# A change to a kernel

A Trainium2 kernel in Tile. Each change is traced through the code before it is run; then its result is given, and at the end why.

## The inputs

From the reference program:

~~~python
D_MODEL = 1024
BATCH = 1
SEQ = 512
DEPTH = 1
CTX_LEN = 256
GRID_W = 64
N_HEADS = 8
HEAD_DIM = 64
V_DIM = 2 * HEAD_DIM
QK_WIDTH = N_HEADS * 2 * HEAD_DIM
ATTN_WIDTH = N_HEADS * V_DIM
POOL_WINDOWS = (2, 4, 8, 16)
POOL_GROUPS = len(POOL_WINDOWS)
POOL_GROUP_DIM = 128
POOL_WIDTH = POOL_GROUPS * POOL_GROUP_DIM
N_BRANCH = 2
D_FF = 2816
ROPE_BASE = 10000.0
ROPE_AXIS_DIM = HEAD_DIM // 2
Q_BLOCK = 128
N_MOD = 9
EPS = 1e-6
Q_OFF = 0
K_OFF = Q_OFF + QK_WIDTH
V_OFF = K_OFF + QK_WIDTH
P_OFF = V_OFF + ATTN_WIDTH
G_OFF = P_OFF + POOL_WIDTH
IN_COLS = G_OFF + N_BRANCH * D_MODEL
kernel_name = "hybrid_diffattn_pool_macaron_dit"
_drawn_inputs = setup_inputs
def setup_inputs(seed: int = 0) -> dict:
    key = jax.random.key(seed)
    ks = jax.random.split(key, 21)
    def nrm(k, shape, s):
        return jax.random.normal(k, shape, jnp.float32) * s
    return {
        "x": nrm(ks[0], (BATCH, SEQ, D_MODEL), 1.0),
        "c": nrm(ks[1], (BATCH, D_MODEL), 1.0),
        "ctx": nrm(ks[2], (BATCH, CTX_LEN, D_MODEL), 1.0),
        "c_ctx": nrm(ks[3], (D_MODEL,), 1.0),
        "w_mod": nrm(ks[4], (DEPTH, D_MODEL, N_MOD * D_MODEL), 0.5 * D_MODEL ** -0.5),
        "b_mod": nrm(ks[5], (DEPTH, N_MOD * D_MODEL), 0.01),
        "g_norm": 1.0 + nrm(ks[6], (DEPTH, 3, D_MODEL), 0.02),
        "w_ffn_gu": nrm(ks[7], (DEPTH, 2, D_MODEL, 2 * D_FF), D_MODEL ** -0.5),
        "w_ffn_down": nrm(ks[8], (DEPTH, 2, D_FF, D_MODEL), D_FF ** -0.5),
        "w_in": nrm(ks[9], (DEPTH, D_MODEL, IN_COLS), D_MODEL ** -0.5),
        "lambda_q1": nrm(ks[10], (DEPTH, HEAD_DIM), 0.1),
        "lambda_k1": nrm(ks[11], (DEPTH, HEAD_DIM), 0.1),
        "lambda_q2": nrm(ks[12], (DEPTH, HEAD_DIM), 0.1),
        "lambda_k2": nrm(ks[13], (DEPTH, HEAD_DIM), 0.1),
        "g_subln": 1.0 + nrm(ks[14], (DEPTH, V_DIM), 0.02),
        "w_pool": nrm(ks[15], (DEPTH, POOL_GROUPS, POOL_GROUP_DIM, POOL_GROUP_DIM), POOL_GROUP_DIM ** -0.5),
        "pool_scale": 1.0 + nrm(ks[16], (DEPTH, POOL_WIDTH), 0.02),
        "w_branch_attn": nrm(ks[17], (DEPTH, ATTN_WIDTH, D_MODEL), ATTN_WIDTH ** -0.5),
        "w_branch_pool": nrm(ks[18], (DEPTH, POOL_WIDTH, D_MODEL), POOL_WIDTH ** -0.5),
        "w_out": nrm(ks[19], (DEPTH, D_MODEL, D_MODEL), D_MODEL ** -0.5),
        "g_final": 1.0 + nrm(ks[20], (D_MODEL,), 0.02),
    }
def setup_inputs(seed=0):
    import zlib
    import numpy as np
    out = dict(_drawn_inputs(seed))
    spreads = {}
    factors = {'b_mod': 5.408,
     'g_norm': 8.0,
     'lambda_q1': 200.0,
     'lambda_k1': 2.924,
     'lambda_q2': 50.704,
     'lambda_k2': 26.168,
     'g_subln': 200.0,
     'pool_scale': 69.341,
     'g_final': 27.467}
    for name, (base, spread) in spreads.items():
        noise = np.random.default_rng([zlib.crc32(name.encode()), seed]).standard_normal(out[name].shape)
        drawn = base * np.exp(spread * noise) if base else spread * noise
        out[name] = jnp.asarray(drawn.astype(out[name].dtype))
    for name, factor in factors.items():
        out[name] = (out[name] * factor).astype(out[name].dtype)
    return out
~~~

## The kernel

This version passes the check below.

~~~python
from collections import deque
from contextlib import ExitStack
import numpy as np
import concourse.bass as bass
import concourse.tile as tile
from concourse import mybir
from concourse._compat import with_exitstack
F32 = mybir.dt.float32
F32R = mybir.dt.float32r
AF = mybir.ActivationFunctionType
ALU = mybir.AluOpType
AX = mybir.AxisListType
PSUM = bass.MemoryType.PSUM
P = 128
D = 1024
KT = D // P
SEQ = 512
CTX = 256
KEYS = SEQ + CTX
FF = 2816
NJ = FF // P
HEADS = 8
WINDOWS = (2, 4, 8, 16)
GRID_W = 64
EPS = 1e-6
OUT_SCALE = 0.8
CHUNKS = (4, 4, 4, 4, 2, 4)
PARTS = 4
FILL_0, FILL_A, FILL_B = 3.9, 2.6, 2.6
Q_COL, K_COL, V_COL, U_COL, G_COL = 0, 1024, 2048, 3072, 3584
V_W = U_COL - V_COL
def shape_constants():
    t = np.arange(SEQ)
    row, col = t // GRID_W, t % GRID_W
    half = 16
    freqs = np.float32(10000.0) ** (-np.arange(half, dtype=np.float32) / np.float32(half))
    cs = np.zeros((2, P, SEQ), np.float32)
    for d in range(P):
        pos = row if (d % 64) < 32 else col
        ang = pos.astype(np.float32) * freqs[d % 16]
        cs[0, d] = np.cos(ang)
        cs[1, d] = np.sin(ang) * np.float32(-1.0 if d % 32 < 16 else 1.0)
    edge = np.zeros((len(WINDOWS), 16), np.float32)
    for g, w in enumerate(WINDOWS):
        lo = np.clip(t - w // 2, 0, SEQ)
        hi = np.clip(t + w - w // 2, 0, SEQ)
        r = np.float32(w) / (hi - lo).astype(np.float32)
        edge[g] = np.concatenate([r[:8], r[-8:]])
    edge = np.ascontiguousarray(np.broadcast_to(edge, (P,) + edge.shape))
    return {"rope": np.ascontiguousarray(cs.transpose(1, 0, 2)), "edge": edge,
            "ident": np.eye(P, dtype=np.float32)}
class Filler:
    def __init__(self):
        self.queue = deque()
        self.debt = 0.0
    def add(self, gen):
        self.queue.append(gen)
    def run(self, us):
        us += self.debt
        while us > 0 and self.queue:
            try:
                us -= next(self.queue[0])
            except StopIteration:
                self.queue.popleft()
        self.debt = us if self.queue else 0.0
    def finish(self, gen):
        while gen in self.queue:
            for _ in self.queue[0]:
                pass
            self.queue.popleft()
        self.debt = 0.0
@with_exitstack
def tile_layer(ctx: ExitStack, tc: tile.TileContext, a: dict, out: bass.AP):
    nc = tc.nc
    pool = lambda name, stack=ctx, **kw: stack.enter_context(
        tc.tile_pool(name=name, reuse_waits="tile", **kw))
    cst = pool("cst", bufs=1)
    wts = pool("wts", bufs=4)
    tmp = pool("tmp", bufs=8)
    hp = pool("hp", bufs=1)
    xo = pool("xo", bufs=1)
    dr = ctx.enter_context(tc.tile_pool(name="dr", bufs=1, space=bass.MemoryType.DRAM))
    LAT, CX = 0, 1
    def f32(ap):
        return ap.bitcast(F32)
    def scratch(n=512):
        t = tmp.tile([P, 512], F32, name="tmp")
        return t[:, 0:n]
    def split(hi, lo, src, lo_engine=None):
        nc.scalar.activation(out=hi, in_=src, func=AF.Copy)
        (lo_engine or nc.vector).tensor_tensor(out=lo, in0=src, in1=f32(hi), op=ALU.subtract)
    def weights(src, lo_engine=None):
        _, k, n = src.shape
        raw = wts.tile([P, 1024], F32, name="w_raw", bufs=3)
        hi = wts.tile([P, 1024], F32R, name="w_hi")
        lo = wts.tile([P, 1024], F32R, name="w_lo")
        v = lambda t: t[:, 0:k * n].rearrange("p (k n) -> p k n", n=n)
        nc.sync.dma_start(out=v(raw), in_=src)
        split(hi[:, 0:k * n], lo[:, 0:k * n], raw[:, 0:k * n], lo_engine)
        return v(hi), v(lo)
    def mm3(outs, wh, wl, acts, start, stop):
        for o, (ah, al) in zip(outs, acts):
            nc.tensor.matmul(out=o, lhsT=wh, rhs=ah, start=start, stop=False)
            nc.tensor.matmul(out=o, lhsT=wh, rhs=al, start=False, stop=False)
        for o, (ah, al) in zip(outs, acts):
            nc.tensor.matmul(out=o, lhsT=wl, rhs=ah, start=False, stop=stop)
        return sum(o.shape[-1] for o in outs) * 3 / 2400.0
    ident = cst.tile([P, P], F32, name="ident")
    c_col, bm_col, gn_col, gf_col, pscale_col, sub_col, NV = 0, 16, 88, 112, 120, 124, 125
    vecs = cst.tile([P, NV], F32, name="vecs")
    nc.sync.dma_start(out=vecs, in_=a["vecs"])
    vec = lambda c: vecs[:, c:c + 1]
    ones = cst.tile([P, P], F32, name="ones")
    nc.vector.memset(ones, 1.0)
    mean_w = cst.tile([P, P], F32, name="mean_w")
    nc.vector.memset(mean_w, 1.0 / D)
    eps = cst.tile([P, 1], F32, name="eps")
    nc.vector.memset(eps, EPS)
    eps_o = cst.tile([P, 1], F32, name="eps_o")
    nc.vector.memset(eps_o, EPS * 2.0 ** -16)
    cond = cst.tile([P, KT, 32], F32, name="cond")
    nc.vector.memset(cond, 0.0)
    dummy = cst.tile([P, 1], F32, name="dummy")
    psum_stack = ExitStack()
    psum = {"ring": pool("ps_a", psum_stack, bufs=7, space=PSUM)}
    ps_m = pool("ps_m", psum_stack, bufs=1, space=PSUM)
    def bank(n=512):
        t = psum["ring"].tile([P, 512], F32, name="ps")
        return t[:, 0:n]
    def table(func, after):
        nc.scalar.activation(out=dummy, in_=after[:, 0:1], func=func, scale=0.0, bias=eps)
    table(AF.Silu, eps)
    for s in range(2):
        nc.scalar.activation(out=cond[:, :, s], in_=vecs[:, c_col + 8 * s:c_col + 8 * s + 8], func=AF.Silu)
    gsub = cst.tile([P, 1], F32, name="gsub")
    nc.vector.tensor_scalar(out=gsub, in0=vec(sub_col), scalar1=OUT_SCALE * 2.0 ** -8, scalar2=None, op0=ALU.mult)
    edge = cst.tile([P, 4, 16], F32, name="edge")
    nlam = cst.tile([P, 1], F32, name="nlam")
    def lambdas():
        lrow = scratch(256).rearrange("p (a b) -> p a b", b=64)
        nc.sync.dma_start(out=lrow, in_=a["lams"].broadcast_to([P, 4, 64]))
        lp = scratch(128).rearrange("p (a b) -> p a b", b=64)
        nc.vector.tensor_tensor(out=lp, in0=lrow[:, 0::2, :], in1=lrow[:, 1::2, :], op=ALU.mult)
        ls = cst.tile([P, 2], F32, name="ls")
        nc.vector.tensor_reduce(out=ls, in_=lp, axis=AX.X, op=ALU.add)
        nc.scalar.activation(out=ls, in_=ls, func=AF.Exp)
        nc.vector.tensor_tensor(out=nlam, in0=ls[:, 1:2], in1=ls[:, 0:1], op=ALU.subtract)
        nc.vector.tensor_scalar(out=nlam, in0=nlam, scalar1=-0.2, scalar2=None, op0=ALU.add)
    mods = cst.tile([P, 72, 2], F32, name="mods")
    half = cst.tile([P, 48], F32, name="half")
    nc.vector.memset(half, 0.0)
    nc.vector.memset(half[:, 16:32], 1.0)
    class StartMods:
        def __init__(self, part):
            self.part, self.tiles = part, {}
        def load(self, kt):
            wm = sw.tile([P, 2, 4, W0], F32, name="wm")
            nc.sync.dma_start(out=wm, in_=a["wm0"][self.part][:, kt:kt + 2].rearrange("p k h (l w) -> p k (h l) w", w=W0))
            for q in range(2):
                self.tiles[kt + q] = wm[:, q]
        def step(self, kt):
            if kt == 0:
                self.acc = ps_m.tile([P, 512], F32, name="acc")
            for j in range(4):
                nc.tensor.matmul(out=self.acc[32 * j:32 * j + 32, 0:W0], lhsT=cond[:, kt, :],
                                 rhs=self.tiles[kt][:, j, :], start=(kt == 0), stop=(kt == KT - 1))
        def finish(self):
            row = scratch(W0)
            nc.vector.tensor_copy(out=row, in_=self.acc[:, 0:W0])
            tp = bank(P)
            nc.tensor.transpose(out=tp, in_=row, identity=ident)
            b0 = 2 * self.part
            nc.vector.tensor_tensor(
                out=mods[:, 0:2 * KT].rearrange("p (h b) s -> p h b s", h=2)[:, :, b0:b0 + 2, :],
                in0=tp.rearrange("p (h l c) -> p h l c", h=2, l=2)[:, :, :, 0:2],
                in1=vecs[:, bm_col:bm_col + 2 * KT].rearrange("p (h b) -> p h b", h=2)[:, :, b0:b0 + 2]
                .unsqueeze(3).broadcast_to([P, 2, 2, 2]), op=ALU.add)
    class Mod:
        def __init__(self, i, pool_, streams, after=None):
            self.i, self.pool, self.streams, self.after = i, pool_, streams, after
        def step(self, kt):
            if kt % 2 == 0:
                self.wm = self.pool.tile([P, 2, D], F32, name="wm")
                if self.after is not None:
                    nc.gpsimd.tensor_copy(out=self.wm[:, 0, 0:1], in_=self.after)
                nc.gpsimd.dma_start(out=self.wm, in_=a["wm"][self.i - 2, kt // 2])
            if kt == 0:
                self.acc = [self.pool.tile([P, D], F32, name="macc", bufs=3) for _ in self.streams]
            for s, acc in zip(self.streams, self.acc):
                wm, c = self.wm[:, kt % 2], cond[:, kt, s:s + 1]
                if kt:
                    nc.vector.scalar_tensor_tensor(out=acc, in0=wm, scalar=c, in1=acc, op0=ALU.mult, op1=ALU.add)
                else:
                    nc.vector.tensor_scalar(out=acc, in0=wm, scalar1=c, scalar2=None, op0=ALU.mult)
        def total(self):
            n, w = len(self.streams), D // 4
            ps = ps_m.tile([P, 512], F32, name="acc")[:, 0:w]
            for j in range(4):
                for s in range(n):
                    nc.tensor.matmul(out=ps[32 * j:32 * j + 32, :], lhsT=half[:, 16 - 16 * s:48 - 16 * s],
                                     rhs=self.acc[s][:, j * w:(j + 1) * w], start=(s == 0), stop=(s == n - 1))
            self.row = scratch(w)
            nc.scalar.activation(out=self.row, in_=ps, func=AF.Copy)
        def finish(self):
            n = len(self.streams)
            tp = bank(8 * n)
            for c in range(2):
                nc.tensor.matmul(out=tp[:, 4 * n * c:4 * n * (c + 1)], lhsT=self.row[:, c * P:(c + 1) * P],
                                 rhs=ident[:, 0::32 // n], start=True, stop=True)
            b = 8 * self.i
            nc.vector.tensor_tensor(
                out=mods[:, b:b + 8, 0:n].rearrange("p (l c) s -> p l c s", c=2),
                in0=tp.rearrange("p (c l s) -> p l c s", c=2, s=n),
                in1=vecs[:, bm_col + b:bm_col + b + 8].rearrange("p (l c) -> p l c", c=2).unsqueeze(3)
                .broadcast_to([P, 4, 2, n]), op=ALU.add)
    def mod(i, kt, s):
        return mods[:, 8 * i + kt, s:s + 1]
    def scale_vec(i, norm, kts=range(KT), ns=2):
        n = len(kts)
        t = mods[:, 8 * i + kts[0]:8 * i + kts[0] + n, 0:ns]
        g = vecs[:, gn_col + 8 * norm + kts[0]:gn_col + 8 * norm + kts[0] + n]
        nc.vector.scalar_tensor_tensor(out=t, in0=t, scalar=1.0, in1=g.unsqueeze(2).broadcast_to([P, n, ns]),
                                       op0=ALU.add, op1=ALU.mult)
    def gate_vec(i, ns=2):
        t = mods[:, 8 * i:8 * i + 8, 0:ns]
        nc.vector.tensor_scalar(out=t, in0=t, scalar1=0.5, scalar2=None, op0=ALU.mult)
    def square_acc(acc, x, first):
        if first:
            nc.scalar.activation(out=acc, in_=x, func=AF.Square)
        else:
            sq = scratch(x.shape[-1])
            nc.scalar.activation(out=sq, in_=x, func=AF.Square)
            nc.vector.tensor_tensor(out=acc, in0=acc, in1=sq, op=ALU.add)
    def spread(cols):
        n = cols.shape[-1]
        o = bank(n * P)
        for t in range(n):
            nc.tensor.transpose(out=o[:, t * P:(t + 1) * P], in_=cols[:, t:t + 1].broadcast_to([P, P]), identity=ident)
        return o
    def norm_rows(acc):
        n = acc.shape[-1]
        m = bank(n)
        nc.tensor.matmul(out=m, lhsT=mean_w, rhs=acc, start=True, stop=True)
        r = scratch(n)
        nc.scalar.activation(out=r, in_=m, func=AF.Sqrt, bias=eps)
        nc.vector.reciprocal(out=r, in_=r)
        return r
    def norm_apply(x, r, scale, shift, hi, lo, use_pool):
        t = scratch(x.shape[-1])
        nc.vector.scalar_tensor_tensor(out=t, in0=x, scalar=scale, in1=r, op0=ALU.mult, op1=ALU.mult)
        if use_pool:
            nc.scalar.activation(out=t, in_=t, func=AF.Identity, bias=shift)
            split(hi, lo, t, nc.gpsimd)
        else:
            nc.scalar.activation(out=hi, in_=t, func=AF.Identity, bias=shift)
            nc.vector.scalar_tensor_tensor(out=lo, in0=t, scalar=shift, in1=f32(hi), op0=ALU.add, op1=ALU.subtract)
    class Norm:
        def __init__(self, acc, xs, x0, s, scale_i, shift_i, h):
            self.acc, self.xs, self.x0, self.s, self.scale_i, self.shift_i, self.h = acc, xs, x0, s, scale_i, shift_i, h
        def stats(self):
            self.r = norm_rows(self.acc)
        def apply(self, kts, use_pool=True):
            x0, n, s = self.x0, self.acc.shape[-1], self.s
            for kt in kts:
                norm_apply(self.xs[kt][:, x0:x0 + n], self.r, mod(self.scale_i, kt, s), mod(self.shift_i, kt, s),
                           self.h[kt][:, 0, x0:x0 + n], self.h[kt][:, 1, x0:x0 + n], use_pool)
        def inserts(self, first):
            r = {first: self.stats}
            later = KT - 1 - first
            for q in range(later):
                kts = range(KT * q // later, KT * (q + 1) // later)
                r[first + 1 + q] = lambda kts=kts: self.apply(kts)
            return r
    hl = [hp.tile([P, 2, SEQ], F32R, name=f"hl{k}") for k in range(KT)]
    def stream_tile():
        t = xo.tile([P, KT, SEQ], F32, name="xo")
        return t, [t[:, k, :] for k in range(KT)]
    xl_all, xl = stream_tile()
    hctx_stack = ExitStack()
    hcp = pool("hcp", hctx_stack, bufs=1, side="right")
    HCW = CTX + 8
    hc_new = lambda: [hcp.tile([P, 2, HCW], F32R, name=f"hc{k}")[:, :, 0:CTX] for k in range(KT)]
    hc = hc_new()
    def h_act(h, kt, t0, t1):
        return h[kt][:, 0, t0:t1], h[kt][:, 1, t0:t1]
    class Hidden:
        def __init__(self, w_gu, j, apool, streams):
            self.w_gu, self.j, self.apool, self.streams = w_gu, j, apool, streams
            self.w = [None, None]
            self.ps = [None, None]
        def prepare(self, part):
            self.w[part] = weights(self.w_gu[part * NJ + self.j, 0])
        def products(self, part, kts, which=None):
            if self.w[part] is None:
                self.prepare(part)
            if self.ps[part] is None:
                self.ps[part] = [bank(n) for _, _, n in self.streams]
            wh, wl = self.w[part]
            idx = range(len(self.streams)) if which is None else which
            us = 0
            for kt in kts:
                us += mm3([self.ps[part][i] for i in idx], wh[:, kt, :], wl[:, kt, :],
                          [h_act(self.streams[i][0], kt, self.streams[i][1], self.streams[i][1] + self.streams[i][2])
                           for i in idx], kt == 0, kt == KT - 1)
            return us
        def close(self):
            total = sum(n for _, _, n in self.streams)
            self.hi = self.apool.tile([P, total], F32R, name="act_hi")
            self.lo = self.apool.tile([P, total], F32R, name="act_lo")
            off = 0
            for i, (_, _, n) in enumerate(self.streams):
                g = scratch(n)
                nc.scalar.activation(out=g, in_=self.ps[0][i], func=AF.Silu)
                nc.vector.tensor_tensor(out=g, in0=g, in1=self.ps[1][i], op=ALU.mult)
                split(self.hi[:, off:off + n], self.lo[:, off:off + n], g)
                off += n
            return self
        def all(self, between=None):
            self.products(0, range(KT))
            if between:
                between()
            self.products(1, range(KT))
            return self.close()
    no_after = lambda *_: None
    def ffn_down(w_down, j0, acts, spans, after=no_after, held=None, lo_engine=None):
        n = len(acts)
        held = {} if held is None else held
        for i in range(KT):
            i0 = i - i % 2
            if i0 not in held:
                held[i0] = weights(w_down[i0 // 2, 0, :, j0:j0 + n], lo_engine)
            wh, wl = held[i0]
            ws = slice((i - i0) * P, (i - i0 + 1) * P)
            outs = [bank(s[1]) for s in spans]
            for k in range(n):
                mm3(outs, wh[:, k, ws], wl[:, k, ws],
                    [(acts[k].hi[:, o:o + m], acts[k].lo[:, o:o + m]) for o, m, *_ in spans],
                    k == 0, k == n - 1)
            for po, (o, m, xs, x0, gate_i, s) in zip(outs, spans):
                xa = xs[i][:, x0:x0 + m]
                nc.vector.scalar_tensor_tensor(out=xa, in0=po, scalar=mod(gate_i, i, s), in1=xa,
                                               op0=ALU.mult, op1=ALU.add)
                after(i, s, x0, xa)
            yield i
    def run(gen, inserts=None):
        for i in gen:
            if inserts and i in inserts:
                inserts[i]()
    def ffn_chunks(w_gu, w_dn, apool, streams, spans, first, between, last):
        j, prev = 0, None
        for ci, nj in enumerate(CHUNKS):
            acts = []
            for jj in range(nj):
                acts.append(first.pop(0) if first else Hidden(w_gu, j + jj, apool, streams).all(between))
                if between:
                    between(ci, jj)
                if prev and (jj == nj - 1 if ci == len(CHUNKS) - 1 else jj == 0):
                    run(ffn_down(w_dn, *prev, spans), between and {2: between, 5: between})
            prev = (j, acts)
            j += nj
        last(*prev)
    class Stats:
        def __init__(self):
            self.acc = {}
        def __call__(self, i, s, x0, xa):
            if i == 0:
                self.acc[s, x0] = scratch(xa.shape[-1])
            square_acc(self.acc[s, x0], xa, i == 0)
    ffn_stack = ExitStack()
    xcp = pool("xcp", ffn_stack, bufs=1)
    xc_all = xcp.tile([P, KT, CTX], F32, name="xc")
    xc = [xc_all[:, k, :] for k in range(KT)]
    start_stack = ExitStack()
    sp = pool("sp", start_stack, bufs=4)
    W0 = D // (2 * PARTS)
    sw = pool("sw", start_stack, bufs=3 * PARTS)
    nc.sync.dma_start(out=xc_all, in_=a["cT"])
    for hf in range(2):
        ks = slice(4 * hf, 4 * hf + 4)
        nc.sync.dma_start(out=xl_all[:, ks], in_=a["xT"][:, ks])
    nc.scalar.dma_start(out=ident, in_=a["ident"])
    first_groups = [StartMods(p) for p in range(PARTS)]
    for kt in range(0, KT, 2):
        first_groups[0].load(kt)
    ssq = cst.tile([P, 6], F32, name="ssq")
    ss = bank(6)
    sqs = {}
    for s, xs, n in ((CX, xc, CTX), (LAT, xl, SEQ)):
        acc = sp.tile([P, n], F32, name=f"sq{s}", bufs=1)
        for kt in range(KT):
            if kt == 0:
                nc.scalar.activation(out=acc, in_=xs[kt], func=AF.Square)
            else:
                sq = sp.tile([P, SEQ], F32, name="sq")[:, 0:n]
                nc.scalar.activation(out=sq, in_=xs[kt], func=AF.Square)
                nc.vector.tensor_tensor(out=acc, in0=acc, in1=sq, op=ALU.add)
        for t in range(n // P):
            i = 2 * (1 - s) + t
            nc.tensor.matmul(out=ss[:, i:i + 1], lhsT=acc[:, t * P:(t + 1) * P], rhs=mean_w[:, 0:1], start=True, stop=True)
    nc.scalar.activation(out=ssq, in_=ss, func=AF.Sqrt, bias=eps)
    nc.vector.reciprocal(out=ssq, in_=ssq)
    rs = {}
    for s, i0, n in ((CX, 0, 2), (LAT, 2, 4)):
        rs[s] = scratch(n * P)
        nc.scalar.activation(out=rs[s], in_=spread(ssq[:, i0:i0 + n]), func=AF.Copy)
    w_gu1, w_dn1 = a["gu"][0], a["dn"][0]
    both = [(hl, 0, SEQ), (hc, 0, CTX)]
    KP = KT // PARTS
    first = [Hidden(w_gu1, j, None, both) for j in range(2)]
    early = [(first[0], 0), (first[0], 1), (first[1], 0)]
    for kt in range(KT):
        first_groups[0].step(kt)
    first_groups[0].finish()
    for p in range(PARTS):
        kts = range(p * KP, (p + 1) * KP)
        if p < len(early):
            early[p][0].prepare(early[p][1])
        if p + 1 < PARTS:
            for kt in range(0, KT, 2):
                first_groups[p + 1].load(kt)
        scale_vec(1, 0, kts)
        for kt in kts:
            for s, xs, h in ((CX, xc, hc), (LAT, xl, hl)):
                norm_apply(xs[kt], rs[s], mod(1, kt, s), mod(0, kt, s), h[kt][:, 0, :], h[kt][:, 1, :], False)
        pieces = [(u, kt) for n, u in enumerate(early) if n <= p for kt in (range((p + 1) * KP) if n == p else kts)]
        pieces.sort(key=lambda q: q[1])
        if p + 1 < PARTS:
            g = first_groups[p + 1]
            for kt in range(KT):
                for (h_, part), k in pieces[len(pieces) * kt // KT:len(pieces) * (kt + 1) // KT]:
                    h_.products(part, [k])
                g.step(kt)
            g.finish()
        else:
            for (h_, part), k in pieces:
                h_.products(part, [k])
    start_stack.close()
    modp = pool("modp", ffn_stack, bufs=2)
    actp = pool("actp", ffn_stack, bufs=7)
    for h_ in first:
        h_.apool = actp
    first[0].close()
    first[1].products(1, range(KT))
    first[1].close()
    pending = []
    for i in range(2, 9):
        m = Mod(i, modp, (LAT, CX) if i < 5 else (LAT,), hl[KT - 1][:, 0, 0:1].bitcast(F32) if i == 2 else None)
        pending += [(m.step, kt) for kt in range(KT)] + [(m.total,), (m.finish,)]
    early_done = lambda: len(pending) <= 60
    def between(ci=None, jj=None):
        for _ in range(2 if early_done() or jj == 1 or ci == 1 else 1):
            if pending:
                f, *arg = pending.pop(0)
                f(*arg)
        if (ci, jj) == (1, 0):
            gate_vec(2)
        if (ci, jj) == (len(CHUNKS) - 1, 0):
            assert not pending
            scale_vec(4, 1)
            scale_vec(7, 2, ns=1)
            gate_vec(8, 1)
            nc.sync.dma_start(out=edge, in_=a["edge"])
            lambdas()
    def last1(j0, acts):
        nonlocal hl, hc
        hl = [hp.tile([P, 2, SEQ], F32R, name=f"hl{k}") for k in range(KT)]
        hc = hc_new()
        st, held = Stats(), {}
        run(ffn_down(w_dn1, j0, acts, [(SEQ, CTX, xc, 0, 2, CX)], st, held, nc.gpsimd), {1: lambda: table(AF.Sqrt, st.acc[CX, 0])})
        run(ffn_down(w_dn1, j0, acts, [(0, 256, xl, 0, 2, LAT)], st, held),
            Norm(st.acc[CX, 0], xc, 0, CX, 4, 3, hc).inserts(1))
        run(ffn_down(w_dn1, j0, acts, [(256, 256, xl, 256, 2, LAT)], st, held),
            Norm(st.acc[LAT, 0], xl, 0, LAT, 4, 3, hl).inserts(1))
        return Norm(st.acc[LAT, 256], xl, 256, LAT, 4, 3, hl)
    norm_last = []
    ffn_chunks(w_gu1, w_dn1, actp, both, [(0, SEQ, xl, 0, 2, LAT), (SEQ, CTX, xc, 0, 2, CX)],
               first, between, lambda *p: norm_last.append(last1(*p)))
    x_dram = dr.tile([KT, P, SEQ], F32, name="x_dram")
    psum_stack.close()
    ffn_stack.close()
    psum_att = ExitStack()
    psum["ring"] = pool("ps_b", psum_att, bufs=4, space=PSUM)
    ps_s = pool("ps_s", psum_att, bufs=2, space=PSUM)
    att = ExitStack()
    rp = pool("rp", att, bufs=1)
    vp = pool("vp", att, bufs=12)
    qp = pool("qp", att, bufs=2)
    ep = pool("ep", att, bufs=4)
    pp = pool("pp", att, bufs=1)
    sm = pool("sm", att, bufs=4)
    rope = rp.tile([P, 2, SEQ], F32, name="rope")
    nc.sync.dma_start(out=rope, in_=a["rope"])
    swap = [(i + 16) % 32 for i in range(32)]
    top, bot = slice(0, 64), slice(64, 128)
    def in_unit(col):
        return a["wi"][col // P - (V_W // P if col >= U_COL else 0), 0]
    def projection(col, streams, done, lo_engine=None):
        wh, wl = weights(in_unit(col), lo_engine)
        outs = []
        for h, t0, n in streams:
            o = bank(n)
            outs.append(o)
            for kt in range(KT):
                us = mm3([o], wh[:, kt, :], wl[:, kt, :], [h_act(h, kt, t0, t0 + n)], kt == 0, kt == KT - 1)
                if kt == KT - 1:
                    done(len(outs) - 1, o)
                yield us
    def rotate(src, eng):
        sh = scratch()
        nc.vector.stream_shuffle(sh, src, swap)
        eng.tensor_tensor(out=sh, in0=sh, in1=rope[:, 1, :], op=ALU.mult)
        t = scratch()
        nc.vector.tensor_tensor(out=t, in0=src, in1=rope[:, 0, :], op=ALU.mult)
        eng.tensor_tensor(out=t, in0=t, in1=sh, op=ALU.add)
        return t
    qk, v = {}, {}
    def keys(hd):
        k = qp.tile([P, 2, KEYS], F32R, name="k")
        qk.setdefault(hd, {})["k"] = k
        off = nc.gpsimd if hd else nc.vector
        def done(i, o):
            sl = slice(0, CTX) if i == 0 else slice(CTX, KEYS)
            t, eng = (o, nc.vector) if i == 0 else (rotate(o, off), off)
            split(k[top, 0, sl], k[bot, 0, sl], t[top], eng)
            split(k[bot, 1, sl], k[top, 1, sl], t[bot], eng)
        yield from projection(K_COL + hd * P, [(hc, 0, CTX), (hl, 0, SEQ)], done, off)
    def queries(hd):
        q = qp.tile([P, 2, SEQ], F32R, name="q")
        ql = qp.tile([P, SEQ], F32R, name="ql")
        qk.setdefault(hd, {}).update(q=q, ql=ql)
        off = nc.gpsimd if hd else nc.vector
        def done(i, o):
            t = rotate(o, off)
            nc.vector.tensor_scalar(out=t, in0=t, scalar1=0.125, scalar2=None, op0=ALU.mult)
            for c, own, other in ((0, top, bot), (1, bot, top)):
                split(q[own, c, :], ql[own, :], t[own], off)
                nc.scalar.activation(out=q[other, c, :], in_=t[own], func=AF.Copy)
        yield from projection(Q_COL + hd * P, [(hl, 0, SEQ)], done, off)
    def values(quarter):
        parts = [weights(a["wv"][quarter, i], nc.gpsimd if quarter else nc.vector) for i in range(2)]
        v[quarter] = []
        for t in range(6):
            h, t0 = (hc, t * P) if t < 2 else (hl, (t - 2) * P)
            o = bank(256)
            for kt in range(KT):
                hh, hlo = h_act(h, kt, t0, t0 + P)
                vh, vl = (w[:, kt % 4, :] for w in parts[kt // 4])
                nc.tensor.matmul(out=o, lhsT=hh, rhs=vh, start=(kt == 0), stop=False)
                nc.tensor.matmul(out=o, lhsT=hh, rhs=vl, start=False, stop=False)
                nc.tensor.matmul(out=o, lhsT=hlo, rhs=vh, start=False, stop=(kt == KT - 1))
                if kt == KT - 1:
                    vh = vp.tile([P, 256], F32R, name="v_hi")
                    vl = vp.tile([P, 256], F32R, name="v_lo")
                    split(vh, vl, o)
                    v[quarter].append((vh, vl))
                if kt % 2:
                    yield 0.65
    v0 = values(0)
    for _ in range(8):
        next(v0)
    norm_last[0].stats()
    for kt in range(KT):
        next(v0)
        norm_last[0].apply([kt])
    nc.sync.dma_start(out=x_dram.rearrange("k p t -> p k t"), in_=xl_all)
    table(AF.Exp, norm_last[0].r)
    _, o_raw = stream_tile()
    def part_of(gen, n):
        for _ in range(n):
            yield next(gen)
    fill = Filler()
    for g in (v0, keys(0), queries(0)):
        for _ in g:
            pass
    need = {}
    for hd in range(1, HEADS):
        for g in (keys(hd), queries(hd)):
            fill.add(g)
            need[hd] = g
        if hd % 2:
            vg = values((hd + 1) // 2) if hd + 1 < HEADS else None
        if vg:
            fill.add(part_of(vg, 12))
    u_ps = {}
    us = []
    PAD = 8
    def pool_windows(g, u):
        w = WINDOWS[g]
        cur, ln, step = u, SEQ + 2 * PAD, 1
        while step < w:
            nxt = hcp.tile([P, SEQ + 2 * PAD], F32, name=f"hc{4 + (g % 2) * 2 + (0 if step in (1, 4) else 1)}")
            nc.gpsimd.tensor_tensor(out=nxt[:, 0:ln - step], in0=cur[:, 0:ln - step], in1=cur[:, step:ln], op=ALU.add)
            cur, ln, step = nxt, ln - step, 2 * step
        b0 = PAD - w // 2
        for c0, e0 in ((0, 0), (SEQ - 8, 8)):
            cs_ = slice(b0 + c0, b0 + c0 + 8)
            nc.vector.tensor_tensor(out=cur[:, cs_], in0=cur[:, cs_], in1=edge[:, g, e0:e0 + 8], op=ALU.mult)
        u = u[:, PAD:PAD + SEQ]
        nc.vector.scalar_tensor_tensor(out=u, in0=cur[:, b0:b0 + SEQ], scalar=1.0 / w, in1=u,
                                       op0=ALU.mult, op1=ALU.subtract)
        return u
    def u_proj(g):
        def done(i, o):
            u = hcp.tile([P, SEQ + 2 * PAD], F32, name=f"hc{g}")
            nc.vector.memset(u[:, 0:PAD], 0.0)
            nc.vector.memset(u[:, PAD + SEQ:], 0.0)
            nc.scalar.activation(out=u[:, PAD:PAD + SEQ], in_=o, func=AF.Copy)
            us.append(pool_windows(g, u))
        yield from projection(U_COL + g * P, [(hl, 0, SEQ)], done, nc.gpsimd)
    def scores(hd, qi):
        q, ql, k = qk[hd]["q"], qk[hd]["ql"], qk[hd]["k"]
        qs = slice(qi * P, (qi + 1) * P)
        st = sm.tile([P, 8], F32, name="st")
        e = []
        for c, own in ((0, top), (1, bot)):
            s = ps_s.tile([P, 2, 512], F32, name="sc")
            for n in range(2):
                ks = slice(n * 384, (n + 1) * 384)
                nc.tensor.matmul(out=s[:, n, 0:384], lhsT=q[:, c, qs], rhs=k[:, c, ks], start=True, stop=False)
                nc.tensor.matmul(out=s[:, n, 0:384], lhsT=ql[own, qs], rhs=k[own, c, ks], start=False, stop=True)
            s = s[:, :, 0:384]
            mx = st[:, c:c + 1]
            nc.vector.tensor_reduce(out=mx, in_=s, axis=AX.XY, op=ALU.max, negate=True)
            ec = ep.tile([P, 2, 384], F32, name="e")
            nc.scalar.activation(out=ec, in_=s, func=AF.Exp, bias=mx, accum_out=st[:, 2 + c:3 + c])
            e.append(ec)
        nc.vector.reciprocal(out=st[:, 4:6], in_=st[:, 2:4])
        nc.vector.tensor_tensor(out=st[:, 6:7], in0=st[:, 5:6], in1=nlam, op=ALU.mult)
        nc.scalar.activation(out=e[1], in_=e[1], func=AF.Copy, scale=st[:, 6:7])
        nc.vector.scalar_tensor_tensor(out=e[0], in0=e[0], scalar=st[:, 4:5], in1=e[1], op0=ALU.mult, op1=ALU.add)
        return e[0].rearrange("p a b -> p (a b)")
    pt = {}
    def flip(hd, qi, prob):
        if qi % 2 == 0:
            for n, kk in (("a", 4), ("b", 2)):
                pt[n] = (pp.tile([P, kk, 256], F32R, name=f"p{n}_hi"), pp.tile([P, kk, 256], F32R, name=f"p{n}_lo"))
        c0 = (qi % 2) * P
        for n, k0, kk in (("a", 0, 4), ("b", 4, 2)):
            tp = bank(kk * P)
            for j in range(kk):
                nc.tensor.transpose(out=tp[:, j * P:(j + 1) * P], in_=prob[:, (k0 + j) * P:(k0 + j + 1) * P],
                                    identity=ident)
            hi, lo = (t[:, :, c0:c0 + P] for t in pt[n])
            split(hi, lo, tp.rearrange("p (k q) -> p k q", q=P))
    def attend(hd, half):
        ve = (hd % 2) * P
        o = bank(256)
        for t in range(6):
            vh, vl = v[hd // 2][t]
            ph, pl = pt["a"] if t < 4 else pt["b"]
            mm3([o], vh[:, ve:ve + P], vl[:, ve:ve + P], [(ph[:, t % 4, :], pl[:, t % 4, :])], t == 0, t == 5)
        nc.vector.tensor_scalar(out=o_raw[hd][:, half * 256:(half + 1) * 256], in0=o, scalar1=2.0 ** 66,
                                scalar2=-2.0 ** 66, op0=ALU.min, op1=ALU.max)
    osum = cst.tile([P, HEADS, 4], F32, name="osum")
    def head_squares(hd):
        sq = scratch()
        nc.scalar.activation(out=sq, in_=o_raw[hd], func=AF.Square, scale=2.0 ** -8)
        ss = bank(4)
        for t in range(4):
            nc.tensor.matmul(out=ss[:, t:t + 1], lhsT=sq[:, t * P:(t + 1) * P], rhs=ones[:, 0:1], start=True, stop=True)
        nc.vector.tensor_copy(out=osum[:, hd, :], in_=ss)
    def head_scale(h0, h1):
        ss = osum[:, h0:h1, :]
        r = cst.tile([P, HEADS, 4], F32, name="orms")[:, 0:h1 - h0, :]
        nc.scalar.activation(out=r, in_=ss, func=AF.Sqrt, scale=1.0 / P, bias=eps_o)
        nc.vector.reciprocal(out=r, in_=r)
        nc.vector.scalar_tensor_tensor(out=ss, in0=ss, scalar=2.0 ** 112, in1=r, op0=ALU.is_lt, op1=ALU.mult)
    def head_norm(hd):
        o = o_raw[hd]
        nc.vector.scalar_tensor_tensor(out=o, in0=o, scalar=gsub, in1=spread(osum[:, hd, :]), op0=ALU.mult, op1=ALU.mult)
    prev = None
    fill.run(FILL_0)
    for hd in range(HEADS):
        if hd:
            fill.finish(need[hd])
        if hd == HEADS - 1:
            for g in range(4):
                fill.add(u_proj(g))
        for qi in range(4):
            prob = scores(hd, qi)
            fill.run(FILL_A)
            if prev:
                flip(*prev)
                fill.run(FILL_B)
                if prev[1] % 2:
                    attend(prev[0], prev[1] // 2)
            if hd and qi == 1:
                head_squares(hd - 1)
            if hd == HEADS - 1 and qi == 3:
                head_scale(0, HEADS - 1)
            prev = (hd, qi, prob)
    while fill.queue:
        fill.run(100)
    flip(*prev)
    def mm_group(wsrc, acts):
        wh, wl = weights(wsrc)
        o = bank()
        k = len(acts)
        for kt in range(k):
            mm3([o], wh[:, kt, :], wl[:, kt, :], [acts[kt]], kt == 0, kt == k - 1)
        return o
    def gates(i, dst):
        hact = [h_act(hl, kt, 0, SEQ) for kt in range(KT)]
        for b in range(2):
            nc.scalar.activation(out=dst[b], in_=mm_group(in_unit(G_COL + b * D + i * P), hact), func=AF.Sigmoid)
        return dst
    sig = {0: gates(0, [scratch(), scratch()])}
    attend(HEADS - 1, 1)
    for hd in range(HEADS - 1):
        head_norm(hd)
    att.close()
    psum_att.close()
    psum["ring"] = pool("ps_c", bufs=8, space=PSUM)
    br = ExitStack()
    def pair(n, p=None):
        p = p or yp
        return p.tile([P, SEQ], F32R, name=f"{n}_hi"), p.tile([P, SEQ], F32R, name=f"{n}_lo")
    yp4 = pool("yp4", br, bufs=1)
    pin = []
    for g in range(4):
        t = pair(f"y{4 + g}", yp4)
        split(*t, us[g])
        pin.append(t)
    hctx_stack.close()
    op = pool("op", br, bufs=1)
    yp = pool("yp", br, bufs=1)
    sgp = pool("sgp", br, bufs=3)
    head_squares(HEADS - 1)
    head_scale(HEADS - 1, HEADS)
    oh = [(op.tile([P, SEQ], F32R, name=f"o_hi{k}"), op.tile([P, SEQ], F32R, name=f"o_lo{k}")) for k in range(HEADS)]
    new_sig = lambda: [sgp.tile([P, SEQ], F32, name=f"sg{b}") for b in range(2)]
    sig[1] = gates(1, new_sig())
    head_norm(HEADS - 1)
    for k in range(HEADS):
        split(*oh[k], o_raw[k])
    wph, wpl = weights(a["wpool"])
    po = []
    for g in range(4):
        o = bank()
        mm3([o], wph[:, g, :], wpl[:, g, :], [pin[g]], True, True)
        t = scratch()
        nc.vector.tensor_scalar(out=t, in0=o, scalar1=vec(pscale_col + g), scalar2=None, op0=ALU.mult)
        po.append(pair(f"po{g}"))
        split(*po[g], t)
    sig[2] = gates(2, new_sig())
    xl_all, xl = stream_tile()
    nc.sync.dma_start(out=xl_all, in_=x_dram.rearrange("k p t -> p k t"))
    ys = []
    for i in range(KT):
        sa, sp_ = sig.pop(i)
        p_ps = mm_group(a["wp"][i, 0], po)
        nc.vector.tensor_tensor(out=sp_, in0=sp_, in1=p_ps, op=ALU.mult)
        a_ps = mm_group(a["wa"][i, 0], oh)
        nc.vector.tensor_tensor(out=sa, in0=sa, in1=a_ps, op=ALU.mult)
        nc.vector.tensor_tensor(out=sa, in0=sa, in1=sp_, op=ALU.add)
        ys.append(pair(f"y{i}", yp4 if i >= 4 else yp))
        split(*ys[i], sa)
        if i + 3 < KT:
            sig[i + 3] = gates(i + 3, new_sig())
    hl = [hp.tile([P, 2, SEQ], F32R, name=f"hl{k}") for k in range(KT)]
    st = Stats()
    def merge_out(t0):
        for i in range(KT):
            wh, wl = weights(a["wo"][i, 0], nc.gpsimd if i % 2 else nc.vector)
            o = bank(256)
            for kt in range(KT):
                mm3([o], wh[:, kt, :], wl[:, kt, :], [tuple(y[:, t0:t0 + 256] for y in ys[kt])], kt == 0, kt == KT - 1)
            xa = xl[i][:, t0:t0 + 256]
            nc.vector.scalar_tensor_tensor(out=xa, in0=o, scalar=mod(5, i, LAT), in1=xa, op0=ALU.mult, op1=ALU.add)
            st(i, LAT, t0, xa)
            yield i
    run(merge_out(0), {4: lambda: table(AF.Sqrt, st.acc[LAT, 0])})
    run(merge_out(256), Norm(st.acc[LAT, 0], xl, 0, LAT, 7, 6, hl).inserts(0))
    br.close()
    ap2 = pool("ap2", bufs=8)
    fp = pool("fp", bufs=2)
    w_gu2, w_dn2 = a["gu"][1], a["dn"][1]
    lat = [(hl, 0, SEQ)]
    first = [Hidden(w_gu2, j, ap2, [(hl, 0, 256), (hl, 256, 256)]) for j in range(2)]
    norm_last = Norm(st.acc[LAT, 256], xl, 256, LAT, 7, 6, hl)
    first[0].products(0, range(KT), [0])
    norm_last.stats()
    first[0].products(1, range(KT), [0])
    norm_last.apply(range(KT))
    first[1].products(0, range(KT), [0])
    table(AF.Silu, norm_last.r)
    for h_, part in ((first[0], 0), (first[0], 1)):
        h_.products(part, range(KT), [1])
    first[0].close()
    first[1].products(0, range(KT), [1])
    first[1].products(1, range(KT))
    first[1].close()
    class Final:
        def __init__(self, t0, st):
            self.t0, self.st, self.xg, self.tp = t0, st, {}, {}
        def __call__(self, i, s, x0, xa):
            self.st(i, s, x0, xa)
            xg = fp.tile([P, 256], F32, name=f"xg{i}")
            nc.vector.tensor_scalar(out=xg, in0=xa, scalar1=vec(gf_col + i), scalar2=None, op0=ALU.mult)
            self.xg[i] = xg
        def flip(self, i):
            for tt in range(2):
                if i % 4 == 0:
                    self.tp[tt, i // 4] = bank()
                nc.tensor.transpose(out=self.tp[tt, i // 4][:, (i % 4) * P:(i % 4 + 1) * P],
                                    in_=self.xg[i][:, tt * P:(tt + 1) * P], identity=ident)
        def scale(self):
            acc = self.st.acc[LAT, self.t0]
            m = bank(2)
            for tt in range(2):
                nc.tensor.matmul(out=m[:, tt:tt + 1], lhsT=acc[:, tt * P:(tt + 1) * P], rhs=mean_w[:, 0:1],
                                 start=True, stop=True)
            r = fp.tile([P, 2], F32, name="fr")
            nc.scalar.activation(out=r, in_=m, func=AF.Sqrt, bias=eps)
            nc.vector.reciprocal(out=r, in_=r)
            for hf in range(2):
                for tt in range(2):
                    res = fp.tile([P, 512], F32, name=f"res{hf}{tt}")
                    if tt:
                        nc.scalar.activation(out=res, in_=self.tp[tt, hf], func=AF.Copy, scale=r[:, tt:tt + 1])
                    else:
                        nc.vector.tensor_scalar(out=res, in0=self.tp[tt, hf], scalar1=r[:, tt:tt + 1], scalar2=None,
                                                op0=ALU.mult)
                    tok = self.t0 + tt * P
                    (nc.scalar if tt else nc.sync).dma_start(out=out[tok:tok + P, hf * 512:(hf + 1) * 512], in_=res)
    def last2(j0, acts):
        st, held = Stats(), {}
        f = [Final(0, st), Final(256, st)]
        run(ffn_down(w_dn2, j0, acts, [(0, 256, xl, 0, 8, LAT)], f[0], held),
            {i: (lambda i=i: (f[0].flip(i - 1), i == 1 and table(AF.Sqrt, st.acc[LAT, 0]))) for i in range(1, KT)})
        steps = {i: (lambda i=i: f[1].flip(i - 1)) for i in range(3, KT)}
        steps[0] = lambda: (f[0].flip(KT - 1), f[0].scale())
        steps[2] = lambda: (f[1].flip(0), f[1].flip(1))
        run(ffn_down(w_dn2, j0, acts, [(256, 256, xl, 256, 8, LAT)], f[1], held), steps)
        f[1].flip(KT - 1)
        f[1].scale()
    ffn_chunks(w_gu2, w_dn2, ap2, lat, [(0, SEQ, xl, 0, 8, LAT)], first, None, last2)
def lay_out(v):
    def units(w, k, n):
        r, c = w.shape
        return w.reshape(r // (k * P), k, P, c // n, n).transpose(3, 0, 2, 1, 4)
    def rows(t):
        return t.reshape(-1, P)
    w_mod, w_in = v["w_mod"][0], v["w_in"][0]
    w0 = D // PARTS
    vecs = [v["c"][0], v["c_ctx"], v["b_mod"][0], v["g_norm"][0], v["g_final"], v["pool_scale"][0], v["g_subln"][0]]
    r = {
        "xT": v["x"][0].T.reshape(KT, P, SEQ).transpose(1, 0, 2),
        "cT": v["ctx"][0].T.reshape(KT, P, CTX).transpose(1, 0, 2),
        "vecs": np.concatenate([rows(t) for t in vecs]).T,
        "lams": np.stack([v[n][0] for n in ("lambda_q1", "lambda_k1", "lambda_q2", "lambda_k2")])[None],
        "wm0": w_mod[:, 0:2 * D].reshape(KT, P, 2, PARTS, w0).transpose(3, 1, 0, 2, 4),
        "wm": units(w_mod[:, 2 * D:], 2, D),
        "gu": np.stack([units(w, KT, P) for w in v["w_ffn_gu"][0]]),
        "dn": np.stack([units(w, NJ, 2 * P) for w in v["w_ffn_down"][0]]),
        "wi": units(np.concatenate([w_in[:, :V_COL], w_in[:, U_COL:]], axis=1), KT, P),
        "wv": units(w_in[:, V_COL:U_COL], 4, 2 * P),
        "wa": units(v["w_branch_attn"][0], KT, P),
        "wp": units(v["w_branch_pool"][0], 4, P),
        "wo": units(v["w_out"][0], KT, P),
        "wpool": v["w_pool"][0].transpose(1, 0, 2),
    }
    r.update(shape_constants())
    return {n: np.ascontiguousarray(t) for n, t in r.items()}
def kernel(**inputs):
    import concourse.bacc as bacc
    from concourse.bass_utils import run_bass_kernel_spmd
    nc = bacc.Bacc("TRN2", target_bir_lowering=False, num_devices=1)
    arrays = lay_out({n: np.asarray(t) for n, t in inputs.items()})
    aps = {n: nc.dram_tensor(f"in_{n}", v.shape, mybir.dt.from_np(v.dtype), kind="ExternalInput").ap()
           for n, v in arrays.items()}
    out = nc.dram_tensor("out", (1, SEQ, D), F32, kind="ExternalOutput").ap()
    with tile.TileContext(nc, schedule_with_timeline_sim=True) as tc:
        tile_layer(tc, aps, out[0])
    r = run_bass_kernel_spmd(nc, [{f"in_{n}": v for n, v in arrays.items()}], core_ids=[0])
    return r.results[0]["out"]
~~~

## The check

Each version is built for the chip and then run in the instruction-level simulator with its race detector on. The run must end, and the outputs must be finite and agree with the reference within bounds. A version can fail by a data race, a semaphore race, a deadlock, NaN or inf, wrong values, a read of memory that it has not written, or a refusal by the build. The simulator fills memory that was never written with NaN and refuses most reads of bytes that still belong to an earlier tile. Tile gives a tile its slot at its first write; tiles of one tag take their slots in the order in which the code first writes them, while other ready work may be reordered; a deadlock over slots is found when the kernel is built.

## Change 1, to the kernel above

~~~diff
--- before.py
+++ after.py
@@ -355,7 +355,7 @@
                 if between:
                     between(ci, jj)
                 if prev and (jj == nj - 1 if ci == len(CHUNKS) - 1 else jj == 0):
-                    run(ffn_down(w_dn, *prev, spans), between and {2: between, 5: between})
+                    run(ffn_down(w_dn, *prev, spans), between and {i: between for i in (1, 3, 5)})
             prev = (j, acts)
             j += nj
         last(*prev)
@@ -452,6 +452,8 @@
             if pending:
                 f, *arg = pending.pop(0)
                 f(*arg)
+                if not arg:
+                    break
         if (ci, jj) == (1, 0):
             gate_vec(2)
         if (ci, jj) == (len(CHUNKS) - 1, 0):
~~~

### Trace

1. Hunk 1, in `ffn_chunks`: the inserts of the first FFN's `ffn_down` go from `{2: between, 5: between}` to `between` at i = 1, 3, 5. It moves where `pending` entries are popped: `wm` and `macc` tiles in `modp`, the `acc` bank in `ps_m`, one `ps` bank, and `mods`. Hunk 2, in `between`: after a popped entry whose `arg` is empty, the loop breaks. It alters how many entries one call takes. Neither hunk adds a tile, tag or shape.

2. The contents of `pending`: seven Mods, i = 2..8. Each contributes eight `(m.step, kt)`, then `(m.total,)` and `(m.finish,)`, ten entries, 70 in all. `f, *arg = pending.pop(0)` gives `arg == [kt]` for a step. For kt = 0 that is `[0]`, a non-empty list, so no break. For `total` and `finish` it is `[]`, so each of these ends its call.

3. Is the end reached? The sum up to `assert not pending` at (5, 0) needs the calls counted. Once Mod 2 is finished, at most 60 entries remain and every call may take two: four calls for eight steps, one for `total`, one for `finish`, so 6 per Mod and 36 for Mods 3..8.

4. Calls available: suppose Mod 2's finish falls in the i = 1 insert of chunk 1. Then i = 3 and 5 give 2, and jj = 1..3 give 6. Chunks 2 and 3 give 2·4 + 3 = 11 each, and chunk 4 gives 2·2 + 3 = 7. Chunk 5, jj = 0, gives 2. The sum is 8 + 22 + 7 + 2 = 39, at least 36. The assert holds, and `scale_vec(4, 1)`, `scale_vec(7, 2, ns=1)` and `gate_vec(8, 1)` come after their finishes.

5. Does the early milestone `gate_vec(2)` at (1, 0) still follow Mod 2's finish? Chunk 0 has no `prev`, hence no inserts. jj = 0 takes a prepared Hidden: `between(0, 0)` pops s0. jj = 1: `between(0, 1)` pops s1, s2. jj = 2: `all(between)` pops s3, `between(0, 2)` pops s4. jj = 3: s5, s6. Seven are popped and 63 remain.

6. Chunk 1, jj = 0: `all(between)` calls `between()` with ci None, `early_done()` is false, and s7 goes, leaving 62. `between(1, 0)` has ci == 1, so `range(2)`. Before the change it popped `total` and `finish`, leaving 60, exactly Mod 2 complete. Now the first pop is `total`, `arg` is `[]`, and the break leaves 61 with `(m.finish,)` still at the head.

7. The same call goes on to `if (ci, jj) == (1, 0): gate_vec(2)`. This is `tensor_scalar` in place on `mods[:, 16:24, 0:2]`. Who has written those bytes? `StartMods.finish` writes only `mods[:, 0:2 * KT]`, columns 0..15. `scale_vec(1, 0, kts)` touches 8..15. The sole writer of 16..23 before this is Mod 2's `finish`, which has not been emitted. `mods` is a one-buffer constant tile with no memset, so the read finds memory never written.

8. Could scheduling move the finish ahead? Dependencies follow the order of the code: the finish comes later and overwrites what `gate_vec(2)` reads and writes, so it must follow. No schedule supplies the data.

9. What follows: `run(ffn_down(...))` starts at once. Its i = 0 and i = 1 updates use `scalar=mod(gate_i, i, s)` with gate_i = 2, thus columns 16 and 17, before the i = 1 insert pops `finish`. Multiplying the unwritten fill, NaN, puts NaN into `xl[0]`, `xl[1]`, `xc[0]` and `xc[1]`. From i = 2 the columns are written but unhalved, as `gate_vec(2)` is never called again, so those updates would be twice too large.

10. Remaining places: the `acc` bank of `ps_m` is written by `total` and emptied into `self.row` in the same function, and `finish` reads only `self.row`, a `tmp` tile with eight slots. A break between the two leaves that row live across a Hidden's work. Here the i = 0 and i = 1 down products take no `tmp` tile, and across `close` the first Hidden takes two, so the ring is not exhausted. Three inserts only shift the steps.

11. Weighing: the fault of step 7 is certain on every schedule and is met first, at the vector instruction of `gate_vec(2)`. NaN in the streams and the missing halving come behind it. The forecast is a failure by a read of never-written columns of `mods`, with NaN as the form it might be reported in instead.

Verdict before the run: it reads memory that it has not written, or goes out of bounds (chance of passing: 2 in 100).

### Result

The version read memory that it had not written, or went out of bounds.

~~~text
RuntimeError: Attempt to read data for sbuf tensor mods_99 (id: 17) accessed memory that's uninitialized
~~~

## Trying a fix

Steps 6 and 7 found it: mods_99 in the message is the `mods` tile, read by `gate_vec(2)` in columns 16..23 while 61 entries remain and Mod 2's `(m.finish,)` heads them. The break must hold off until Mod 2 is finished, at 60.

~~~diff
--- before.py
+++ after.py
@@ -453,5 +453,5 @@
                 f, *arg = pending.pop(0)
                 f(*arg)
-                if not arg:
+                if not arg and early_done():
                     break
         if (ci, jj) == (1, 0):
~~~

At (1, 0) `total` leaves 61, `early_done()` is false, and the second pop is `finish`, ahead of `gate_vec(2)` and the down products. Sixty entries remain, needing 36 calls; 9 + 11 + 11 + 7 + 2 = 40 are available before the assert. Later rows still live across a break, yet at most two `tmp` tiles intervene among eight slots. The added insert brings only a small risk. Chance of passing: 94 in 100.

The patched version passed the check.

The pass bears out the cause: `finish` is now emitted before `gate_vec(2)`, and the fault is cured; the patched version was not run on a chip. It gives up the break after Mod 2's `total` alone; the later breaks and all three inserts stay. No run tested the insert hunk alone. The cause's "must hold off" is too strong: one more entry popped before `between(1, 0)` would also do, with the break kept.

## Why change 1 failed

The deciding rule comes from the code: Mod 2's `finish` alone fills the columns that `gate_vec(2)` rescales at `(1, 0)`, so it has to be emitted by that call. In the kernel that passed, the call's `range(2)` protected this line: its second pop ran `finish`.

By the code a chip would be harmed (not run): the first down products would use stale gates, and the later ones gates that were never halved.

The trace in hindsight. The forecast was right. Step 6 decided it, with 62 entries before `between(1, 0)` and 61 after it; step 7 found the unwritten read. Recounted: 70 entries, seven popped in chunk 0, and 39 calls against 36 needed on step 4's supposition; the patched version has 40. The result agrees with step 7's claim that nothing else writes those columns; the message names only the tile, and the columns come from the code. The NaN products and missing halving of step 9 were not reached by the run; by the code the patched version has neither.

To carry over. When a change alters how many queued steps one call emits, count the entries popped up to each fixed milestone, such as `gate_vec(2)` at `(1, 0)`, as well as up to the final assert.
